# A change to a kernel

A Trainium2 kernel in raw Bass. Each change is traced through the code before it is run; then its result is given, and at the end why.

## The inputs

From the reference program:

~~~python
D_MODEL = 1024
BATCH = 1
SEQ = 128
DEPTH = 4
DEC_BATCH = 1
DEC_SEQ = 128
PAST_LEN = 128
GRID_W = 64
N_MIXERS = 3
N_A = (DEPTH + 2) // 3
N_B = (DEPTH + 1) // 3
N_C = DEPTH // 3
NORM_EPS = 1e-6
D_FF = 256 * ((8 * D_MODEL // 3 + 255) // 256)
FFN_CONV = 3
ML_D_IN = 2 * D_MODEL
ML_HEADS = 4
ML_DK = ML_D_IN // (2 * ML_HEADS)
ML_DV = ML_D_IN // ML_HEADS
ML_CONV = 3
ML_CHUNK = 128
HEAD_DIM = 64
SWA_HEADS = D_MODEL // HEAD_DIM
SWA_KV = SWA_HEADS // 4
SWA_WINDOW = 128
Q_BLOCK = 128
ROPE_BASE = 10000.0
NA_HEADS = D_MODEL // HEAD_DIM
NA_KH = 8
NA_KW = 16
NEG_INF = -1e30
kernel_name = 'hybrid_mlstm_swa_natten_diffusion_step'
~~~

The reference program's inputs, by name, type and shape:

~~~text
x_prompt: float32 [1, 128, 1024]
x_sample: float32 [1, 128, 1024]
state_mlstm_C: float32 [1, 2, 2, 4, 256, 512]
state_mlstm_n: float32 [1, 2, 2, 4, 256]
state_mlstm_m: float32 [1, 2, 2, 4]
cache_swa_k: float32 [1, 1, 4, 128, 64]
cache_swa_v: float32 [1, 1, 4, 128, 64]
cache_na_k: float32 [1, 1, 16, 128, 64]
cache_na_v: float32 [1, 1, 16, 128, 64]
c: float32 [1, 1024]
c_ctx: float32 [1024]
ada_w: float32 [4, 1024, 6144]
ada_b: float32 [4, 6144]
norm_w: float32 [4, 2, 1024]
final_norm_w: float32 [1024]
ffn_w_up: float32 [4, 1024, 5632]
ffn_conv_w: float32 [4, 3, 5632]
ffn_conv_b: float32 [4, 5632]
ffn_w_down: float32 [4, 2816, 1024]
ml_w_up: float32 [2, 1024, 4096]
ml_conv_w: float32 [2, 3, 2048]
ml_conv_b: float32 [2, 2048]
ml_w_qk: float32 [2, 2048, 2048]
ml_w_v: float32 [2, 2048, 2048]
ml_w_gate: float32 [2, 2048, 16]
ml_b_gate: float32 [2, 16]
ml_norm_w: float32 [2, 2048]
ml_skip: float32 [2, 2048]
ml_w_down: float32 [2, 2048, 1024]
swa_w_qkv: float32 [1, 1024, 1536]
swa_sink: float32 [1, 16]
swa_w_o: float32 [1, 1024, 1024]
na_w_qkv: float32 [1, 1024, 3072]
na_rpb: float32 [1, 16, 15, 31]
na_w_o: float32 [1, 1024, 1024]
~~~

## The kernel

This version passes the check below. Parts that the changes do not touch are left out, as marked.

~~~python
import math
import numpy as np
import concourse.bass as bass
import concourse.mybir as mybir
F32 = mybir.dt.float32
F32R = mybir.dt.float32r
ALU = mybir.AluOpType
ACT = mybir.ActivationFunctionType
AX_X = mybir.AxisListType.X
P = 128
D = 1024
DEPTH = 4
T = 128
NS = 2
TOK = NS * T
# ... lines 16 to 21 left out
MH = 4
# ... lines 23 to 45 left out
COL = {}
# ... lines 47 to 122 left out
def unit(u, nk):
    if nk == KD and u < 4 * nk:
        half, rest = divmod(u, 2 * nk)
        pair, rest = divmod(rest, nk)
        return pair, half * nk // 2 + rest // 2, rest % 2
    pair, rest = divmod(u, 2 * nk)
# ... lines 129 to 134 left out
        pair, k, rest = unit(u, w.shape[0] // P)
# ... lines 136 to 138 left out
def host_tile(tile, w):
    kind, i = tile[0], tile[1]
    j = ML_INDEX.get(i, 0)
    if kind == "ada":
        p, k = divmod(tile[2], ADA_PHASE)
        rows = w["ada_w"][i][k * P:(k + 1) * P]
# ... lines 145 to 172 left out
def host_arrays(w):
# ... lines 174 to 178 left out
    def put(name, a, rows=P):
        a = np.asarray(a, f)
        small[:rows, COL[name]:COL[name] + a.shape[1]] = a
    r = np.arange(P)
    put("ident", np.eye(P))
# ... lines 184 to 203 left out
    for j in range(2):
        small[0:MH, COL["m0"] + j] = w["state_mlstm_m"][0, j, 0]
        small[32:32 + MH, COL["m0"] + j] = w["state_mlstm_m"][0, j, 1]
# ... lines 207 to 211 left out
    ada_b[:, :, 0:NS] = w["ada_b"].reshape(DEPTH, 6, D)[:, MOD_SOURCE].reshape(DEPTH, 3, 4, 1, ADA_N).transpose(0, 2, 3, 1, 4)
# ... lines 213 to 228 left out
OUTPUTS = [("y_prompt", (1, T, D)), ("y_sample", (1, T, D)), ("new_C", (1, 2, 2, MH, DK, DV)),
           ("new_n", (1, 2, 2, MH, DK)), ("new_m", (1, 2, 2, MH)),
           ("swa_k", (1, 1, KV, T, HD)), ("swa_v", (1, 1, KV, T, HD)),
           ("na_k", (1, 1, NH, T, HD)), ("na_v", (1, 1, NH, T, HD))]
def build(nc, io):
    base = (nc.sbuf_base + 63) // 64 * 64
    KB = 1024
    def sb(name, cols, dt, at, rows=P):
        return nc.alloc_sbuf_tensor_at(name, [rows, cols], dt, offset=base + at)
# ... lines 238 to 243 left out
    rA, rB, rX, rT, rW = 88 * KB, 120 * KB, 152 * KB, 168 * KB, 184 * KB
# ... lines 245 to 249 left out
    v = sb("v", NS * DIN, F32, rB)
    ST = sb("ST", MH * TOK, F32, rB + 16 * KB)
# ... lines 252 to 255 left out
    E, Pw, Em, den = ([sb(f"{name}{b}", 2 * TOK, F32, stage_a[b] + 2 * KB * o) for b in range(2)]
                      for o, name in enumerate(("E", "Pw", "Em", "den")))
# ... lines 258 to 260 left out
    hn = sb("hn", NS * DV, F32, rW + 4 * KB)
# ... lines 262 to 265 left out
    wg_raw = sb("wg_raw", KI * 16, F32, rT)
    wg_hi = sb("wg_hi", KI * 16, F32R, rT + 1 * KB)
    wg_lo = sb("wg_lo", KI * 16, F32R, rT + 2 * KB)
    Q = sb("Q", KD * TOK, F32, rT)
    K = sb("K", KD * TOK, F32, rT + 8 * KB)
    t1 = [sb(f"t1_{b}", 2 * TOK, F32, rW + 2 * KB * b) for b in range(2)]
# ... lines 272 to 277 stand in the diff
    G_lo = sb("G_lo", 2 * NJ * TOK, F32R, rA + 22 * KB)
    qrow = sb("qrow", NS * D, F32, rA)
    krow = sb("krow", NS * D, F32, rA + 8 * KB)
    vrow = sb("vrow", NS * D, F32, rA + 16 * KB)
    rope_t = sb("rope_t", 512, F32, rA + 28 * KB)
    rope_u = sb("rope_u", 512, F32, rA + 30 * KB)
# ... lines 284 to 289 left out
    O_hi = sb("O_hi", KD * TOK, F32R, rW)
# ... lines 291 to 293 left out
    yrow = sb("yrow", NS * D, F32, rA + 8 * KB)
    at = 192 * KB
    def small_sb(name, cols, dt=F32, rows=P):
        nonlocal at
        t = sb(name, cols, dt, at, rows)
# ... lines 299 to 303 left out
    coef_a = small_sb("coef_a", KD * NS)
    coef_b = small_sb("coef_b", KD * NS)
    coef_g = [small_sb(f"coef_g{v}", KD * NS) for v in range(2)]
    cond = small_sb("cond", KD * NS)
    cond_wide = small_sb("cond_wide", KD * ADA_M)
    rstd = small_sb("rstd", NS)
    half_pow = small_sb("half_pow", NS)
    var = small_sb("var", NS)
    bn = small_sb("bn", NS * 6)
    mv = small_sb("mv", NS * 2)
    ccol = small_sb("ccol", NS * 36)
# ... lines 315 to 319 left out
    last_e = small_sb("last_e", 2 * MH)
# ... lines 321 to 328 left out
    ps = [nc.alloc_psum_tensor(f"ps{b}", [P, 512], F32) for b in range(8)]
    ACC, UP, ADA_PS, MISC = ps[0:4], ps[4:6], ps[6], ps[7]
    SCORES = (UP[1], MISC)
    def sc(name, k=0, n=1, rows=P, r0=0):
        return small[r0:r0 + rows, COL[name] + k:COL[name] + k + n]
    ident = small[:, COL["ident"]:COL["ident"] + P]
    def v3(ap, b):
        return ap.rearrange("p (a b) -> p a b", b=b)
    names = """raw0 raw1 raw2 raw3 hi_done lo_done half_used
        loads x_loaded cond_silu cond_zero cond_done ada_used misc_init
        adab_landed modb_done modT_mm modT_done
        sq_done sqa_done ssq_mm xvar_done pool_chain rstd_done rbc_mm hm_done hf_done hhi_done h_done x_done dve_link
# ... lines 341 to 347 stand in the diff
        cache_landed bias_landed row_a row_d row_k row_v roped tq_mm tq_a tq_d tk_mm tk_a tk_d kv_landed
        s_mm nm_done exp_done esink_in esink_done rsum_done pn_done pt_mm pt_a pt_d o_mm o_hi o_lo
        yt_mm yrow_a yrow_d y_landed""".split()
    S = {n: nc.alloc_semaphore(n) for n in names}
    raw_landed = [S[f"raw{r}"] for r in range(RAW)]
    def landed(eng, n):
# ... lines 354 to 389 left out
    def y_columns(g):
        return v3(yrow[:, :], D)[:, :, g * TOK:(g + 1) * TOK]
# ... lines 392 to 399 left out
    with nc.Block() as block:
# ... lines 401 to 412 left out
        def _(pe):
            def weights_stationary(n, chunk, k0, bank, first, last, norm=None):
                for h in range(2):
                    m = 2 * n + h
                    pe.wait_ge(S["lo_done"], m + 1)
                    for k in range(4):
                        if norm is not None and k % 2 == 0:
                            pe.wait_ge(S["h_done"], 4 * norm + 2 * h + k // 2 + 1)
                        for b in range(2):
                            c = slice(k * 256 + b * P, k * 256 + b * P + P)
# ... lines 423 to 427 left out
                            pe.matmul(out, w_hi, x_hi, start=st, stop=False, skip_group_check=True)
                            pe.matmul(out, w_hi, x_lo, start=False, stop=False, skip_group_check=True)
                            mm = pe.matmul(out, w_lo, x_hi, start=False, stop=en, skip_group_check=True)
                    mm.then_inc(S["half_used"], 1)
            def rows_stationary(n, chunk, first, last):
                for h in range(2):
                    m = 2 * n + h
                    pe.wait_ge(S["lo_done"], m + 1)
                    for s in range(NS):
# ... lines 437 to 476 left out
            def ada(i, g):
# ... lines 478 to 482 left out
                for j in range(4):
                    mm = pe.matmul(ADA_PS[32 * j:32 * j + ADA_M, 0:ADA_N], cond_wide[:, k * ADA_M:(k + 1) * ADA_M],
                                   raw[r % RAW][:, j * ADA_N:(j + 1) * ADA_N], start=k == 0, stop=k == ADA_PHASE - 1,
                                   skip_group_check=True)
# ... lines 487 to 492 left out
            def mod_rows(i, phase):
                pe.wait_ge(S["modb_done"], 3 * i + phase + 1)
                for b in range(4):
                    mm = pe.transpose(ADA_PS[:, b * P:(b + 1) * P], mod_b[:, b * P:(b + 1) * P], ident)
# ... lines 497 to 502 left out
            def square_sums(q):
                pe.wait_ge(S["sqa_done"], 3 * (q + 1))
                for s in range(NS):
                    pe.matmul(MISC[:, s:s + 1], sqa[:, s * T:(s + 1) * T], sc("ones"), start=s == 0, stop=False,
                              skip_group_check=True)
                for c in range(2):
                    pe.wait_ge(S["sq_done"], 5 * q + 4 + c)
                    for s in range(NS):
                        mm = pe.matmul(MISC[:, s:s + 1], sq[1][:, c * TOK + s * T:c * TOK + (s + 1) * T], sc("ones"),
                                       start=False, stop=c == 1, skip_group_check=True)
                mm.then_inc(S["ssq_mm"], 1)
            def roots(q):
                pe.wait_ge(S["rstd_done"], q + 1)
                for s in range(NS):
                    mm = pe.matmul(MISC[:, TOK + s * T:TOK + (s + 1) * T], rstd[:, s:s + 1].to_broadcast([P, P]), ident,
                                   start=s == 0, stop=s == 1, skip_group_check=True)
# ... lines 519 to 527 left out
            def mlstm(i):
                j = ML_INDEX[i]
                n0 = INDEX["ml_x", i, 0]
                for t in range(8):
                    pe.wait_ge(S["conv_done"], 8 * j + t + 1)
                    weights_stationary(n0 + t, both(H_hi, H_lo), 0, UP[t % 2], True, True,
# ... lines 534 to 537 left out
                for k in range(KI):
                    w_hi, w_lo = wg_hi[:, 16 * k:16 * k + 16], wg_lo[:, 16 * k:16 * k + 16]
                    a_hi, a_lo = both(A_hi, A_lo)(k)
                    pe.matmul(MISC[0:16, 0:TOK], w_hi, a_hi, start=k == 0, stop=False)
                    pe.matmul(MISC[0:16, 0:TOK], w_hi, a_lo, start=False, stop=False)
                    mm = pe.matmul(MISC[0:16, 0:TOK], w_lo, a_hi, start=False, stop=k == KI - 1)
# ... lines 544 to 546 left out
                for t in range(16):
                    if t % 2 == 0:
                        pe.wait_ge(S["qk_evac"], 8 * j + t // 2 + 1)
                    weights_stationary(n0 + t, both(B_hi, B_lo), 8 * (t % 2), UP[(t // 2) % 2], t % 2 == 0, t % 2 == 1)
# ... lines 551 to 553 left out
                for b in range(2):
                    for hs in range(4 * b, 4 * b + 4):
                        h, s = hs // 2, hs % 2
                        for c in range(2):
                            mm = pe.matmul(ACC[b][:, (hs % 4) * T:(hs % 4 + 1) * T], col(K, 2 * h + c, s),
                                           col(Q, 2 * h + c, s), start=hs % 4 == 0 and c == 0, stop=c == 1,
                                           skip_group_check=True)
                    mm.then_inc(S["st_mm"], 1)
                for b in range(2):
                    for c in range(4):
                        mm = pe.transpose(ACC[2 + b][:, c * P:(c + 1) * P], col(K, 4 * b + c, 0), ident)
                    mm.then_inc(S["st_mm"], 1)
                pe.wait_ge(S["row_dve"], ROW_DVE * j + ROW_C)
                for s in range(NS):
                    mm = pe.transpose(MISC[:, 36 * s:36 * s + 36], gc[0:36, s * T:(s + 1) * T], ident[0:36, 0:36])
                mm.then_inc(S["c_mm"], 1)
                n0 = INDEX["ml_v", i, 0, 0]
                for half in range(2):
                    if half == 0:
                        pe.wait_ge(S["st_evac"], 4 * (j + 1))
                    else:
                        pe.wait_ge(S["v_evac_a"], 4 * j + 2)
# ... lines 576 to 594 stand in the diff
                for h in range(MH):
                    values(i, j, h)
                    state(j, h)
                    fill(HEAD_FILL[i][h])
                    gate_z(max(1, 2 * h))
                    head_rows(j, h)
                    if h == 0 and i == 0:
                        mod_rows(i, 1)
                    if h + 1 == MH:
# ... lines 604 to 606 left out
                n0 = INDEX["ml_down", i, 0]
                def ready(half):
                    if half < 4:
                        pe.wait_ge(S["z_lo"], 2 + 8 * j + 2 * half + 2)
                for t in range(8):
# ... lines 612 to 638 stand in the diff
                          skip_group_check=True)
                for d in range(2):
                    for c in range(2):
                        o = 16 * j + (4 * d + h) * 2 + c
                        mm = pe.matmul(UP[0][:, (2 * d + 1) * T:(2 * d + 2) * T],
                                       sc("n0", o).to_broadcast([P, P]), state_queries(h, d)[:, c, :],
                                       start=False, stop=d == 1 and c == 1, skip_group_check=True)
                mm.then_inc(S["den_mm"], 1)
            def values(i, j, h):
                q = 4 * j + h
                n = INDEX["ml_C", i, h]
                pe.wait_ge(S["pt_done"], q + 1)
                pe.matmul(ACC[0][:, :], PT[:, h * TOK:h * TOK + T], v[:, h * DV:(h + 1) * DV], start=True, stop=True)
                pe.matmul(ACC[1][:, :], PT[:, h * TOK + T:(h + 1) * TOK], v[:, DIN + h * DV:DIN + (h + 1) * DV],
                          start=True, stop=False, skip_group_check=True)
                pe.wait_ge(S["qs_lo_done"], q + 1)
                for d in range(2):
                    m = 2 * n + d
                    pe.wait_ge(S["lo_done"], m + 1)
                    for c in range(2):
                        o = slice((2 * c + d) * T, (2 * c + d + 1) * T)
                        for a, w in ((qs_hi, spl_hi), (qs_hi, spl_lo), (qs_lo, spl_hi)):
                            mm = pe.matmul(ACC[1][:, :], a[:, o], w[m % SPL][:, c * DV:(c + 1) * DV], start=False,
                                           stop=d == 1 and c == 1 and a is qs_lo, skip_group_check=True)
                    mm.then_inc(S["half_used"], 1)
            def state(j, h):
# ... lines 665 to 676 left out
                for d in range(2):
                    mm = pe.matmul(MISC[0:1, d * DK:(d + 1) * DK], last_e[:, 2 * h + d:2 * h + d + 1],
                                   knat[:, h * DK:(h + 1) * DK], start=d == 0, stop=d == 1, skip_group_check=True)
                mm.then_inc(S["n_mm"], 1)
            def head_rows(j, h):
# ... lines 682 to 684 left out
                for f in range(4):
                    for s in range(NS):
                        o = ((f % 2) * 2 + s) * T
                        mm = pe.transpose(ACC[2 + f // 2][:, o:o + T], hn[:, s * DV + f * P:s * DV + (f + 1) * P], ident)
                mm.then_inc(S["ht_mm"], 1)
            def attention(i):
                a = i - 1
                nb = 4 if a == 0 else 8
                A, B = (ACC[0], ACC[1]), (UP[1], MISC)
# ... lines 694 to 697 left out
                def queries(hh, banks, rows, roped=None):
                    pe.wait_ge(S["row_a"], rows)
                    pe.wait_ge(S["row_d"], rows)
                    if roped:
                        pe.wait_ge(S["roped"], roped)
                    for b in range(2):
                        for p in range(4):
                            pr, s = 4 * hh + 2 * b + p // 2, p % 2
                            mm = pe.transpose(banks[b][:, p * T:(p + 1) * T],
                                              qrow[:, s * D + pr * P:s * D + (pr + 1) * P], ident)
                        mm.then_inc(S["tq_mm"], 1)
                def keys(hh):
                    for b, bank in enumerate((ACC[2], ACC[3], UP[0])):
                        for p in range(4):
                            blk, src = divmod(12 * hh + 4 * b + p, 3)
                            rows = cache[:, blk * P:(blk + 1) * P] if src == 2 else \
                                krow[:, src * nb * P + blk * P:src * nb * P + (blk + 1) * P]
                            mm = pe.transpose(bank[:, p * T:(p + 1) * T], rows, ident)
                        mm.then_inc(S["tk_mm"], 1)
                def scores(u):
# ... lines 718 to 722 left out
                    for p in range(4):
# ... lines 724 to 727 left out
                        mm = pe.matmul(SCORES[p // 2][:, (p % 2) * width:(p % 2 + 1) * width], q_,
                                       kT[r0:r0 + HD, blk * 3 * T + s * T:blk * 3 * T + s * T + width],
                                       start=p % 2 == 0, stop=p % 2 == 1, skip_group_check=True)
# ... lines 731 to 902 left out
            def ffn(i):
# ... lines 904 to 918 left out
                def ready(half):
                    if half < 6:
                        pe.wait_ge(S["glo_done"], NJ * i + min(2 * half + 2, NJ))
# ... lines 922 to 938 left out
            for g in range(4):
                pe.wait_ge(S["hm_done"], 4 * 2 * DEPTH + g + 1)
                for s in range(NS):
                    for c in range(2):
                        k = 2 * g + c
                        mm = pe.transpose(ACC[g][:, s * TOK + c * P:s * TOK + (c + 1) * P],
                                          yT[:, k * TOK + s * T:k * TOK + (s + 1) * T], ident)
                mm.then_inc(S["yt_mm"], 1)
        @block.scalar
        def _(act):
            def copy(out, in_, sem, scale=1.0):
                act.activation(out, in_, ACT.Copy, scale=scale).then_inc(S[sem], 1)
            def square(q, pair):
# ... lines 952 to 958 left out
                for c in range(parts):
# ... lines 960 to 963 left out
                    o = slice(c * 512 // parts, (c + 1) * 512 // parts)
# ... lines 965 to 981 left out
            def mlstm(i):
# ... lines 983 to 992 left out
                for t in range(8):
                    split_hi(act, n0 + t + 1)
                    tile_used(act, n0 + t)
                    copy(part(A_hi, t), UP[t % 2][:, :], "xm_hi")
                    for b in range(2):
                        w = COL["ml_conv_w"] + (3 * j + 1) * KI + 2 * t + b
                        c = COL["ml_conv_b"] + j * KI + 2 * t + b
                        act.activation(t1[t % 2][:, b * TOK:(b + 1) * TOK], UP[t % 2][:, b * TOK:(b + 1) * TOK],
# ... lines 1001 to 1009 left out
                for g in range(4):
                    split_hi(act, n0 + 2 * g + 1)
                    if g == 0:
                        act.wait_ge(S["gates_mm"], j + 1)
                        act.activation(g16[0:16, :], MISC[0:16, 0:TOK], ACT.Identity,
                                       bias=sc("b_gate", j, rows=16)).then_inc(S["g16_done"], 1)
                        act.wait_ge(S["g16_done"], j + 1)
                        if j:
                            act.wait_ge(S["row_dve"], ROW_DVE * j)
                        for k, (t, r) in enumerate([(gI, 0), (gF, 0), (gI, 32), (gF, 32)]):
                            act.dma_start(t[r:r + 4, :], g16[4 * k:4 * k + 4, :]).then_inc(S["rows_landed"], 16)
                    if g == 1:
                        act.wait_ge(S["row_dve"], ROW_DVE * j + ROW_ABS)
                        act.activation(gA[0:36, :], gA[0:36, :], ACT.Exp, scale=-1.0).then_inc(S["row_act"], 1)
                        act.wait_ge(S["row_act"], ROW_ACT * j + 1)
                        act.activation(gA[0:36, :], gA[0:36, :], ACT.Ln, bias=1.0).then_inc(S["row_act"], 1)
                    if g == 3:
                        act.wait_ge(S["row_dve"], ROW_DVE * j + ROW_G)
                        act.activation(RBW[0:36, :], RB[0:36, T:TOK], ACT.Exp,
                                       bias=sc("m0", j, rows=36)).then_inc(S["row_act"], 1)
                    split_hi(act, n0 + 2 * g + 2)
                    tile_used(act, n0 + 2 * g + 1)
                    copy(Q[:, g * 512:(g + 1) * 512], UP[g % 2][:, :], "qk_evac", scale=DK ** -0.5)
                n0 += 8
                for g in range(4):
                    split_hi(act, n0 + 2 * g + 1)
# ... lines 1036 to 1051 stand in the diff
                def z_silu(t):
                    tile_used(act, INDEX["ml_z", i, t])
                    act.wait_ge(S["z_mul"], 8 * j + t + 1)
                    act.activation(t1[t % 2][:, :], UP[t % 2][:, :], ACT.Silu).then_inc(S["z_silu"], 1)
                def z_hi(t):
                    act.wait_ge(S["z_mul"], 2 + 8 * j + t + 1)
                    copy(part(A_hi, t), part(XCS, t), "z_hi")
                def queries(h):
                    if h:
                        tile_used(act, INDEX["ml_C", i, h - 1])
                    copy(qs_hi[:, :], Q[:, 2 * h * TOK:(2 * h + 2) * TOK], "qs_hi_done")
# ... lines 1063 to 1067 left out
                act.wait_ge(S["pt_done"], 4 * (j + 1))
                act.wait_ge(S["qs2_done"], 4 * (j + 1))
# ... lines 1070 to 1080 left out
                for h in range(1, MH):
                    state(i, j, h)
                    if h + 1 < MH:
# ... lines 1084 to 1086 left out
                    if h + 1 < MH:
                        split_c(h + 1)
                    else:
                        split_hi(act, INDEX["ml_down", i, 0])
                    z_hi(2 * h)
                    z_silu(2 * h + 1)
                    z_hi(2 * h + 1)
# ... lines 1094 to 1099 stand in the diff
                for d in range(2):
                    for s in range(NS):
                        o = (2 * d + s) * T
                        act.activation(E[h % 2][:, o:o + T], E[h % 2][:, o:o + T], ACT.Exp,
# ... lines 1104 to 1110 stand in the diff
            def keys(j, h):
                q = 4 * j + h
                if h >= 2:
                    act.wait_ge(S["cn_mm"], 4 * q - 4)
                act.wait_ge(S["e_done"], 5 * q + 5)
                for d in range(2):
                    act.activation(kw[h % 2][:, d * DK:(d + 1) * DK], knat[:, h * DK:(h + 1) * DK], ACT.Identity,
                                   scale=last_e[:, 2 * h + d:2 * h + d + 1]).then_inc(S["kw_done"], 1)
            def state(i, j, h):
# ... lines 1120 to 1126 left out
                for d in range(2):
                    act.dma_start(io["new_C"][0, j, d, h].rearrange("(c p) v -> p c v", p=P),
                                  v3(c_stage[:, d * HALF:(d + 1) * HALF], DV)).then_inc(S["c_landed"], 16)
# ... lines 1130 to 1132 left out
                copy(n_out[0:1, :], MISC[0:1, :], "n_evac")
# ... lines 1134 to 1136 left out
            def attention(i):
# ... lines 1138 to 1145 left out
                def rows(t, hh, bank):
# ... lines 1147 to 1150 left out
                def keys(hh):
                    for b, bank in ((0, ACC[2]), (2, UP[0])):
# ... lines 1153 to 1176 left out
                def attended(u):
                    act.wait_ge(S["o_mm"], 8 * a + u + 1)
                    copy(out_pairs(O_hi, u // 2, u % 2), v3(UP[0][:, 0:TOK], T), "o_hi")
                if a == 0:
# ... lines 1181 to 1183 left out
                    for s in range(NS):
                        act.wait_ge(S["row_k"], s + 1)
                        copy(vrow[:, s * 512:(s + 1) * 512].rearrange("p (h e d) -> p h e d", e=2, d=HD),
                             ACC[s][:, 256:512].rearrange("p (h e d) -> p h e d", e=1, d=HD)
                             .to_broadcast([P, KV, 2, HD]), "row_v")
# ... lines 1189 to 1194 left out
                    rows(qrow, 0, UP[1])
# ... lines 1196 to 1309 left out
            act.activation(cond[:, :], sc("cond", 0, 2 * KD), ACT.Silu).then_inc(S["cond_silu"], 1)
# ... lines 1311 to 1315 left out
            for k, name in enumerate(("z_silu", "qk_evac")):
                act.activation(credit[0:1, 4 + k:5 + k], sc("ones", rows=1), ACT.Copy).then_inc(S[name], 2)
# ... lines 1318 to 1342 left out
        def _(dve):
# ... lines 1344 to 1378 left out
            def inverse_rms(q):
                link.wait()
                dve.wait_ge(S["ssq_mm"], q + 1)
                dve.tensor_scalar(var[:, :], MISC[:, 0:NS], 1.0, D * EPS, ALU.mult, ALU.add).then_inc(S["xvar_done"], 1)
# ... lines 1383 to 1419 left out
            def side_taps(dst, bank, blk, before, after, half_sem, half_base, done_sem):
# ... lines 1421 to 1424 left out
                for b, (d, p) in enumerate(views):
                    dve.scalar_tensor_tensor(d[:, :, 1:T], p[:, :, 0:T - 1], small[:, before + blk + b:before + blk + b + 1],
                                             d[:, :, 1:T], ALU.mult, ALU.add).then_inc(S[half_sem], 1)
# ... lines 1428 to 1435 left out
            def mlstm(i):
# ... lines 1437 to 1462 left out
                for g in range(4):
# ... lines 1464 to 1470 left out
                    if g == 2:
                        dve.wait_ge(S["row_act"], ROW_ACT * j + 2)
# ... lines 1473 to 1475 left out
                        def scan(dst, src, add, op, initial):
                            for r0, step in ((0, 1), (32, -1)):
                                for s in range(NS):
                                    o = slice(s * T, (s + 1) * T)
                                    rows = slice(r0, r0 + MH)
                                    other = gz[rows, 0:T] if add else src[rows, o][:, ::step]
                                    init = initial(r0, s)
                                    row(dve.tensor_tensor_scan(dst[rows, o][:, ::step], src[rows, o][:, ::step],
# ... lines 1484 to 1488 left out
                        scan(gG, gc, False, ALU.max,
                             lambda r0, s: sc("m0", j, rows=MH, r0=r0) if s else 0.0)
                        dve.wait_ge(S["xcs_done"], 2 + 8 * (j + 1))
                        row(dve.tensor_scalar(RB[0:36, 0:TOK], gG[0:36, :], -1.0, None, ALU.mult))
                        row(dve.scalar_tensor_tensor(RB[0:36, TOK:2 * TOK], gb[0:36, :], -1.0, gG[0:36, :],
                                                     ALU.mult, ALU.subtract))
# ... lines 1495 to 1497 left out
                        for r0, last in ((0, TOK + T - 1), (32, TOK)):
                            dve.tensor_scalar(m_out[r0:r0 + MH, :], RB[r0:r0 + MH, last:last + 1], -1.0, None,
                                              ALU.mult).then_inc(S["m_done"], 1)
                    split_lo(dve, n0 + 2 * g + 2)
                splits(n0 + 8, 8)
                for b in range(4):
                    dve.wait_ge(S["st_mm"], 4 * j + b + 1)
# ... lines 1505 to 1507 left out
                row(dve.tensor_copy(ccol[:, :], MISC[:, 0:72]))
                assert row.n == ROW_DVE * (j + 1)
                dve.wait_ge(S["st_evac"], 4 * (j + 1))
                for half in range(2):
                    n0 = INDEX["ml_v", i, half, 0]
                    for t in range(8):
                        split_lo(dve, n0 + t + 1)
                        h, step = divmod(8 * half + t, 4)
                        if step == 0:
                            arguments(j, h)
                        elif step == 2:
                            reciprocals(j, h)
                        elif step == 3:
                            scaled_queries(j, h)
                    tile_used(dve, n0 + 7)
                    for c in range(2):
                        o = DIN + half * 1024 + c * 512
                        dve.tensor_copy(v[:, o:o + 512], ACC[2 + c][:, :]).then_inc(S["v_evac_d"], 1)
                dve.wait_ge(S["xcs_done"], 2 + 8 * (j + 1))
                def z_mul(t):
                    dve.wait_ge(S["hc_done"], 4 * j + t // 2 + 1)
                    dve.wait_ge(S["z_silu"], 2 + 8 * j + t + 1)
                    dve.tensor_tensor(part(XCS, t), part(XCS, t), t1[t % 2][:, :], ALU.mult).then_inc(S["z_mul"], 1)
# ... lines 1531 to 1554 left out
                for h in range(1, MH):
                    head(i, j, h)
                    if h + 1 < MH:
                        queries(j, h + 1)
                    split_z(2 * h + 1)
                    if h + 1 == MH:
# ... lines 1561 to 1563 left out
                    if h + 1 < MH:
# ... lines 1565 to 1567 left out
                    z_lo(2 * h)
                    z_mul(2 * h + 1)
                    z_lo(2 * h + 1)
                    if h + 1 < MH:
                        split_z(2 * h + 2)
                mod_columns(i, 2)
# ... lines 1574 to 1589 stand in the diff
                own = den[h % 2]
                dve.wait_ge(S["den_mm"], q + 1)
                if h >= 2:
                    dve.wait_ge(S["pt_done"], q - 1)
                link(dve.scalar_tensor_tensor(own[:, :], UP[0][:, :], -1.0, Em[h % 2][:, :], ALU.mult, ALU.max))
                link.wait()
                link(dve.tensor_tensor(own[:, :], UP[0][:, :], own[:, :], ALU.max))
                link.wait()
                dve.reciprocal(own[:, :], own[:, :]).then_inc(S["den_done"], 1)
            def scaled_queries(j, h):
                q = 4 * j + h
                dve.wait_ge(S["den_done"], q + 1)
                for d in range(2):
                    ins = dve.tensor_tensor(state_queries(h, d), state_queries(h, d),
                                            den[h % 2][:, d * TOK + T:(d + 1) * TOK].unsqueeze(1).to_broadcast([P, 2, T]),
                                            ALU.mult)
                ins.then_inc(S["qs2_done"], 1)
            def queries(j, h):
                q = 4 * j + h
                dve.wait_ge(S["qs_hi_done"], q + 1)
                dve.tensor_tensor(qs_lo[:, :], Q[:, 2 * h * TOK:(2 * h + 2) * TOK], qs_hi[:, :].bitcast(F32),
                                  ALU.subtract).then_inc(S["qs_lo_done"], 1)
            def head(i, j, h):
# ... lines 1613 to 1615 left out
                for s in range(NS):
                    link(dve.bn_stats(bn[:, 6 * s:6 * s + 6], ACC[s][:, :]))
                link.wait()
                for s in range(NS):
                    ins = dve.bn_aggr(mv[:, 2 * s:2 * s + 2], bn[:, 6 * s:6 * s + 6])
                ins.then_inc(S["var_done"], 1)
                dve.wait_ge(S["root_done"], q + 1)
                dve.wait_ge(S["var_done"], q + 1)
                for s in range(NS):
                    dve.tensor_scalar(hn[:, s * DV:(s + 1) * DV], ACC[s][:, :], mv[:, 2 * s:2 * s + 1],
                                      rstd[:, s:s + 1], ALU.subtract, ALU.mult).then_inc(S["hn_done"], 1)
            def head_columns(j, h):
                q = 4 * j + h
                dve.wait_ge(S["ht_mm"], q + 1)
                for f in range(4):
                    k = 4 * h + f
                    o = slice(k * TOK, (k + 1) * TOK)
                    ins = dve.scalar_tensor_tensor(XCS[:, o], ACC[2 + f // 2][:, (f % 2) * TOK:(f % 2 + 1) * TOK],
                                                   sc("ml_norm_w", j * KI + k), XCS[:, o], ALU.mult, ALU.add)
                ins.then_inc(S["hc_done"], 1)
            def rope(t, c0, count):
# ... lines 1637 to 1641 left out
                tab = sc("sin", 0, 64).rearrange("p (f e w) -> p f e w", f=2, e=2)
                for f in range(2):
                    for e in range(2):
                        link(dve.tensor_tensor(uv[:, :, f, e, :], xv[:, :, f, 1 - e, :],
                                               tab[:, f, e, :].unsqueeze(1).to_broadcast([P, heads, 16]), ALU.mult))
                link(dve.tensor_tensor(v3(rope_t[:, 0:w], HD), v3(t[:, c0:c0 + w], HD),
                                       sc("cos", 0, 64).unsqueeze(1).to_broadcast([P, heads, HD]), ALU.mult))
                link.wait()
                dve.tensor_tensor(t[:, c0:c0 + w], rope_t[:, 0:w], rope_u[:, 0:w], ALU.add).then_inc(S["roped"], 1)
            def attention(i):
# ... lines 1652 to 1656 left out
                def rows(t, hh, bank):
# ... lines 1658 to 1664 left out
                def maxima(u):
# ... lines 1666 to 1669 left out
                    if s == 0 or a == 0:
                        for b in range(2):
                            link(dve.tensor_reduce(mx[:, 2 * b:2 * b + 2], v3(SCORES[b][:, 0:2 * width], width),
                                                   AX_X, ALU.max))
                    else:
                        for b in range(2):
                            sa, sp_ = v3(Sa[:, b * 512:(b + 1) * 512], TOK), v3(SCORES[b][:, :], TOK)
                            hd = 4 * g + 2 * b
                            link(dve.scalar_tensor_tensor(sa[:, :, 0:T], sp_[:, :, 0:T], HD ** -0.5,
                                                          v3(bias[:, hd * T:(hd + 2) * T], T), ALU.mult, ALU.add))
                            link(dve.tensor_scalar(sa[:, :, T:TOK], sp_[:, :, T:TOK], HD ** -0.5, None, ALU.mult))
# ... lines 1681 to 1689 left out
                    else:
                        dve.tensor_scalar(nm[:, :], mx[:, :], -1.0 if s else -HD ** -0.5, None,
                                          ALU.mult).then_inc(S["nm_done"], 1)
# ... lines 1693 to 1710 left out
                if a == 0:
# ... lines 1712 to 1714 left out
                    for s in range(NS):
                        dve.tensor_copy(
                            krow[:, s * 512:(s + 1) * 512].rearrange("p (h e d) -> p h e d", e=2, d=HD),
                            ACC[s][:, 0:256].rearrange("p (h e d) -> p h e d", e=1, d=HD)
                            .to_broadcast([P, KV, 2, HD])).then_inc(S["row_k"], 1)
# ... lines 1720 to 1882 left out
            for g in (1, 3):
                dve.wait_ge(S["yt_mm"], g + 1)
                dve.tensor_copy(y_columns(g), v3(ACC[g][:, :], TOK)).then_inc(S["yrow_d"], 1)
        @block.gpsimd
        def _(pool):
# ... lines 1888 to 1907 left out
            def norm(q, shift=True):
# ... lines 1909 to 1911 left out
                for g in range(4 if shift else 0):
                    pool.wait_ge(S["hm_done"], 4 * q + g + 1)
                    t = v3(hf[g % 2][:, :], T)
                    pool.tensor_tensor(t, t, coef_b[:, 4 * g:4 * g + 4].unsqueeze(2).to_broadcast([P, 4, T]),
                                       ALU.add).then_inc(S["hf_done"], 1)
            for i in range(DEPTH):
                norm(2 * i)
                if MIXER[i] == "mlstm":
                    j = ML_INDEX[i]
                    for t in range(8):
# ... lines 1922 to 1924 left out
                        pool.tensor_tensor(v3(XCS[:, t * 512:(t + 1) * 512], TOK), v3(ow[t % 2][:, :], TOK),
                                           skip.unsqueeze(2).to_broadcast([P, 2, TOK]),
                                           ALU.mult).then_inc(S["xcs_done"], 1)
                    for h in range(MH):
                        q = 4 * j + h
                        weights = v3(ST[:, h * TOK:(h + 1) * TOK], TOK)
                        pool.wait_ge(S["e_done"], 5 * q + 5)
                        if h >= 2:
                            pool.wait_ge(S["den_mm"], q - 1)
                        pool.tensor_tensor(v3(Pw[h % 2][:, :], TOK), v3(E[h % 2][:, :], TOK),
                                           weights.to_broadcast([P, 2, TOK]), ALU.mult).then_inc(S["p_done"], 1)
                        pool.wait_ge(S["den_done"], q + 1)
                        pool.wait_ge(S["den_mm"], q + 1)
                        chain(pool.tensor_tensor(Pw[h % 2][:, :], Pw[h % 2][:, :], den[h % 2][:, :], ALU.mult))
                        chain.wait()
                        pool.tensor_tensor(PT[:, h * TOK:(h + 1) * TOK], Pw[h % 2][:, 0:TOK], Pw[h % 2][:, TOK:2 * TOK],
                                           ALU.add).then_inc(S["pt_done"], 1)
                    for h in range(MH):
                        q = 4 * j + h
                        pool.wait_ge(S["var_done"], q + 1)
                        if q:
                            pool.wait_ge(S["hn_done"], 2 * q)
                        chain(pool.tensor_scalar(var[:, :], v3(mv[:, :], 2)[:, :, 1], 1.0, EPS, ALU.mult, ALU.add))
                        chain.wait()
                        pool.tensor_tensor(rstd[:, :], var[:, :], half_pow[:, :], ALU.pow).then_inc(S["root_done"], 1)
                else:
                    for u in range(8):
                        width = (1 + u % 2) * T
                        pool.wait_ge(S["rsum_done"], 8 * (i - 1) + u + 1)
                        ev = v3(Ea[u % 2][:, 0:4 * width], width)
                        pool.tensor_tensor(ev, ev, rsum[:, :].unsqueeze(2).to_broadcast([P, 4, width]),
                                           ALU.mult).then_inc(S["pn_done"], 1)
                norm(2 * i + 1)
                for j in range(NJ):
                    k = NJ * i + j
                    pool.wait_ge(S["sg_done"], k + 1)
                    pool.wait_ge(S["cv_done"], k + 1)
                    if k >= 2:
# ... lines 1963 to 1969 stand in the diff
    import concourse.bacc as bacc
    from concourse.bass_utils import run_bass_kernel_spmd
    nc = bacc.Bacc("TRN2", target_bir_lowering=False, num_devices=1, dynamic_dma_scratch_size=1024)
    arrays = {f"in_{k}": np.ascontiguousarray(a) for k, a in
              host_arrays({k: np.asarray(a) for k, a in inputs.items()}).items()}
    io = {}
    for k, a in arrays.items():
        io[k[3:]] = nc.dram_tensor(k, a.shape, F32, kind="ExternalInput").ap()
    for name, shape in OUTPUTS:
        io[name] = nc.dram_tensor(f"out_{name}", shape, F32, kind="ExternalOutput").ap()
# ... lines 1980 to 1982 left out
~~~

## The check

Each version is built for the chip and then run in the instruction-level simulator with its race detector on. The run must end, and the outputs must be finite and agree with the reference within bounds. A version can fail by a data race, a semaphore race, a deadlock, NaN or inf, wrong values, a read of memory that it has not written, or a refusal by the build. The simulator fills memory that was never written with NaN and refuses most reads of bytes that still belong to an earlier tile.

## Change 1, to the kernel above

~~~diff
--- before.py
+++ after.py
@@ -272,6 +272,8 @@
     ow = [sb(f"ow{b}", 2 * TOK, F32, rW + 4 * KB + 2 * KB * b) for b in range(2)]
     RB = sb("RB", 2 * TOK, F32, rW)
     RBW = sb("RBW", T, F32, rW + 2 * KB)
+    wide = [sb(f"wide{b}", 2 * T, F32, rW + 4 * KB + KB * b) for b in range(2)]
+    rows_out = nc.dram_tensor("rows_out", (2, 36, 2 * TOK + T), F32, kind="Internal").ap()
     tg, tv, sg, gt = ([sb(f"{name}{b}", 2 * TOK, F32, rX + 4 * KB * o + 2 * KB * b) for b in range(2)]
                       for o, name in enumerate(("tg", "tv", "sg", "gt")))
     G_hi = sb("G_hi", 2 * NJ * TOK, F32R, rA)
@@ -341,7 +343,7 @@
         xm_hi xm_lo t1_done conv_half conv_done xc_done xc_hi xc_lo xcs_done
         wg_landed wg_hi_done wg_done gates_mm g16_done rows_landed row_dve row_act c_mm
         qk_evac st_mm st_evac v_evac_a v_evac_d
-        bc_mm arg_done e_done em_done qs_done p_done den_mm den_done qs2_done qs_hi_done qs_lo_done pt_done var_done
+        rows_kept bc_even bc_odd arg_done e_done em_done qs_done p_done den_mm den_done qs2_done qs_hi_done qs_lo_done pt_done var_done
         root_done hn_done ht_mm hc_done kw_done cn_mm cn_evac n_mm n_evac c_landed n_landed m_done m_landed
         z_silu z_mul z_hi z_lo
         tg_done cg_half cg_done tv_done cv_half cv_done sg_done gt_done ghi_done glo_done
@@ -576,19 +578,14 @@
                         pe.wait_ge(S["v_evac_d"], 4 * j + 2)
                     for t in range(8):
                         h, step = divmod(8 * half + t, 4)
-                        if step == 0 and h != 2:
-                            state_rows(j, h)
                         rows_stationary(n0 + 8 * half + t, lambda k, s: both(A_hi, A_lo)(2 * t + k, s),
                                         t == 0, t == 7)
                         if step == 1:
                             denominators(j, h)
-                    if half == 0:
-                        state_rows(j, 2)
                 def gate_z(t):
                     pe.wait_ge(S["z_silu"], 8 * j + t + 1)
                     weights_stationary(INDEX["ml_z", i, t], both(H_hi, H_lo), 0, UP[t % 2], True, True)
                 pe.wait_ge(S["den_done"], 4 * (j + 1))
-                pe.wait_ge(S["em_done"], 8 * (j + 1))
                 gate_z(0)
                 pe.wait_ge(S["v_evac_a"], 4 * (j + 1))
                 pe.wait_ge(S["v_evac_d"], 4 * (j + 1))
@@ -612,27 +609,10 @@
                     project(n0, t, KI, both(A_hi, A_lo), ready)
                     if t == 2:
                         pe.wait_ge(S["n_evac"], MH * (j + 1))
-            def state_rows(j, h):
-                q = 4 * j + h
-                if h == 0:
-                    pe.wait_ge(S["row_dve"], ROW_DVE * (j + 1))
-                    pe.wait_ge(S["row_act"], ROW_ACT * (j + 1))
-                else:
-                    pe.wait_ge(S["den_done"], q)
-                    pe.wait_ge(S["em_done"], 2 * q)
-                    pe.wait_ge(S["qs_done"], q)
-                for d in range(2):
-                    r = slice(32 * d, 32 * d + MH)
-                    pe.matmul(UP[d][:, :], ident[r, 32 * d + h:32 * d + h + 1].to_broadcast([MH, P]), RB[r, :],
-                              start=True, stop=True)
-                for d in range(2):
-                    mm = pe.matmul(MISC[:, d * T:(d + 1) * T],
-                                   ident[0:36, 32 * d + h:32 * d + h + 1].to_broadcast([36, P]), RBW[0:36, :],
-                                   start=d == 0, stop=d == 1, skip_group_check=True)
-                mm.then_inc(S["bc_mm"], 1)
             def denominators(j, h):
                 q = 4 * j + h
-                pe.wait_ge(S["em_done"], 2 * q + 2)
+                if q:
+                    pe.wait_ge(S["den_done"], q)
                 pe.wait_ge(S["p_done"], q + 1)
                 pe.wait_ge(S["qs_done"], q + 1)
                 pe.matmul(UP[0][:, :], sc("ones").to_broadcast([P, P]), Pw[h % 2][:, :], start=True, stop=False,
@@ -1036,16 +1016,27 @@
                     split_hi(act, n0 + 2 * g + 2)
                     tile_used(act, n0 + 2 * g + 1)
                     copy(K[:, g * 512:(g + 1) * 512], UP[g % 2][:, :], "qk_evac")
+                    if g == 0:
+                        act.wait_ge(S["row_dve"], ROW_DVE * j + ROW_RB)
+                        act.wait_ge(S["row_act"], ROW_ACT * (j + 1))
+                        act.dma_start(rows_out[j, :, 0:2 * TOK], RB[0:36, :]).then_inc(S["rows_kept"], 16)
+                        act.dma_start(rows_out[j, :, 2 * TOK:2 * TOK + T], RBW[0:36, :]).then_inc(S["rows_kept"], 16)
                 act.wait_ge(S["m_done"], 2 * (j + 1))
                 for d in range(2):
                     act.dma_start(io["new_m"][0, j, d:d + 1, :].rearrange("a h -> h a"),
                                   m_out[32 * d:32 * d + MH, :]).then_inc(S["m_landed"], 16)
+                act.wait_ge(S["rows_kept"], 32 * (j + 1))
+                act.wait_ge(S["st_mm"], 4 * (j + 1))
+                for h in range(2):
+                    state_rows(j, h)
                 for half in range(2):
                     n0 = INDEX["ml_v", i, half, 0]
                     for t in range(8):
                         split_hi(act, n0 + t + 1)
                         if t % 4 == 0:
                             exps(j, 2 * half + t // 4)
+                        if half == 0 and t % 4 == 3:
+                            state_rows(j, 2 + t // 4)
                     tile_used(act, n0 + 7)
                     for c in range(2):
                         copy(v[:, half * 1024 + c * 512:half * 1024 + (c + 1) * 512], ACC[c][:, :], "v_evac_a")
@@ -1094,6 +1085,16 @@
                     if h + 1 < MH:
                         split_z(2 * h + 2)
                 project(INDEX["ml_down", i, 0], 8, KI, 2 * i + 1)
+            def state_rows(j, h):
+                q = 4 * j + h
+                if h >= 2:
+                    act.wait_ge(S["den_done"], q - 1)
+                    act.wait_ge(S["p_done"], q - 1)
+                    act.wait_ge(S["qs_done"], q - 1)
+                pair = rows_out[j, h:h + 33:32, :]
+                for t, o, w in ((E, 0, TOK), (Em, TOK, TOK), (wide, 2 * TOK, T)):
+                    act.dma_start(v3(t[h % 2][:, :], w), pair[:, o:o + w].unsqueeze(0).to_broadcast([P, 2, w])
+                                  ).then_inc(S[("bc_even", "bc_odd")[h % 2]], 16)
             def exps(j, h):
                 q = 4 * j + h
                 act.wait_ge(S["arg_done"], 2 * q + 2)
@@ -1104,7 +1105,7 @@
                                        bias=ccol[:, 36 * s + 32 * d + h:36 * s + 32 * d + h + 1]
                                        ).then_inc(S["e_done"], 1)
                 for d in range(2):
-                    act.activation(Em[h % 2][:, d * TOK:(d + 1) * TOK], UP[d][:, TOK:2 * TOK],
+                    act.activation(Em[h % 2][:, d * TOK:(d + 1) * TOK], Em[h % 2][:, d * TOK:(d + 1) * TOK],
                                    ACT.Exp).then_inc(S["em_done"], 1)
                 act.wait_ge(S["e_done"], 5 * q + 4)
                 copy(last_e[:, 2 * h:2 * h + 2], E[h % 2][:, T - 1:TOK + 1:TOK - T + 1], "e_done")
@@ -1574,16 +1575,14 @@
                 project(INDEX["ml_down", i, 0], 8, KI, 2 * i)
             def arguments(j, h):
                 q = 4 * j + h
-                dve.wait_ge(S["bc_mm"], q + 1)
-                if h >= 2:
-                    dve.wait_ge(S["p_done"], q - 1)
+                dve.wait_ge(S[("bc_even", "bc_odd")[h % 2]], 48 * (q // 2 + 1))
                 for d, mask in enumerate(("mask_f", "mask_b")):
-                    dve.tensor_tensor(v3(E[h % 2][:, d * TOK:(d + 1) * TOK], T), v3(UP[d][:, 0:TOK], T),
-                                      sc(mask, 0, T).unsqueeze(1).to_broadcast([P, NS, T]),
+                    rows = v3(E[h % 2][:, d * TOK:(d + 1) * TOK], T)
+                    dve.tensor_tensor(rows, rows, sc(mask, 0, T).unsqueeze(1).to_broadcast([P, NS, T]),
                                       ALU.add).then_inc(S["arg_done"], 1)
                 for d in range(2):
                     ins = dve.tensor_tensor(state_queries(h, d), state_queries(h, 1),
-                                            MISC[:, d * T:(d + 1) * T].unsqueeze(1).to_broadcast([P, 2, T]), ALU.mult)
+                                            wide[h % 2][:, d * T:(d + 1) * T].unsqueeze(1).to_broadcast([P, 2, T]), ALU.mult)
                 ins.then_inc(S["qs_done"], 1)
             def reciprocals(j, h):
                 q = 4 * j + h
@@ -1963,7 +1962,7 @@
                         pool.wait_ge(S["glo_done"], k - 1)
                     pool.tensor_tensor(gt[j % 2][:, :], sg[j % 2][:, :], tv[j % 2][:, :], ALU.mult).then_inc(S["gt_done"], 1)
             norm(2 * DEPTH, shift=False)
-ROW_ABS, ROW_C, ROW_G, ROW_DVE = 1, 8, 13, 15
+ROW_ABS, ROW_C, ROW_G, ROW_RB, ROW_DVE = 1, 8, 13, 14, 15
 ROW_ACT = 3
 MISC_INIT = 9
 def kernel(**inputs):
~~~

### Trace

1. Hunks in order.
- Buffers: `wide[0]`, `wide[1]`, 256 F32 columns each, at rW+4 KB and rW+5 KB; DRAM `rows_out` of (2, 36, 640).
- Semaphores: `bc_mm` goes; `rows_kept`, `bc_even`, `bc_odd` come.
- PE value loop: the `state_rows` calls and one `em_done` wait go.
- PE functions: `state_rows` goes with its waits on `row_dve`, `row_act`, `den_done`, `em_done` and `qs_done`; `denominators` swaps `em_done` for `den_done`.
- ACT K loop: two stores of RB and RBW at g=0. Then come waits on `rows_kept` and `st_mm`, and `state_rows` for h=0,1; h=2,3 follow at t=3 and t=7 of half 0.
- ACT `state_rows`: three broadcast loads per head.
- ACT `exps`: Em becomes in place.
- DVE `arguments`: reads E and `wide` instead of UP and MISC.
- Constant `ROW_RB` = 14.

2. Is 14 the right row? ROW_C is 8. The gG scan makes 2×2 = 4 rows, giving 12. The first RB write is 13, which matches ROW_G, and the second is 14. The ccol copy is 15, as `assert row.n == ROW_DVE * (j + 1)` demands. For j=1 the wait is 29, also after the second RB write. RBW is the third `row_act` step, and `ROW_ACT * (j + 1)` waits for it. Both stores therefore read finished bytes. Their sources, partitions 0:36, were written over exactly 0:36.

3. Could ACT block at K g=0? It has already passed ROW_G at Q g=3. Row 14 needs gb and gG, plus `xcs_done`, which was met before row 13. No printed line makes row 14 need a later ACT step.

4. Shapes and content. `rows_out[j, h:h+33:32, :]` with h=0 takes rows 0 and 32; with h=3 it takes 3 and 35, stop 36, inside 36. The slice is [2, w], then [1, 2, w], then [128, 2, w].
- E receives columns 0:256, so E[:, d·256...] holds RB row 32d+h, first half, which is what UP[d][:, 0:TOK] held.
- Em receives 256:512, as UP[d][:, TOK:2*TOK] did.
- `wide` receives 512:640 in two blocks of 128, where MISC[:, d*T...] was.

The values agree. The DMA sides are F32 in SBUF and DRAM with a contiguous last dimension. A repeated source is allowed; each destination element is named once.

5. DRAM order. The loads read what the stores wrote, and the Trainium skill (DMA: Bandwidth & Descriptors) says a shared queue does not order these. ACT waits `rows_kept` ≥ 32(j+1), and each layer's two stores add 32. The full count means both landed.

6. Can the `bc` waits be met by other increments? Even heads: q=0 waits 48, q=2 waits 96, q=4 waits 144, q=6 waits 192. Odd heads: q=1 waits 48, q=3 waits 96, q=5 waits 144. The h=2 loads are issued only after `den_done` ≥ q-1 = 1, and DVE reaches that only past its own wait of 48. For h=3, `den_done` ≥ 2 lies past the odd wait. Between layers, ACT's waits on the new layer's `row_dve` put DVE past all older waits. Three loads on one count are harmless, because only the full 48 is awaited.

7. Overwriting E, Em and wide for h=2. E[0]'s readers are DVE's mask add, the exps and `last_e` on ACT, and the pool product. `p_done` ≥ 1 follows the pool's wait on `e_done` ≥ 5, the fifth increment being the `last_e` copy itself. Em[0] is read by the first DVE step of `reciprocals`, ended before `den_done` 1. wide[0] is read by the two multiplies before `qs_done` 1. The three waits cover all three buffers; h=3 is the same with 2.

8. First writes for h=0,1. `wide` sits on `ow`. Pool's last `ow` reads raise `xcs_done` to 2+8(j+1), DVE awaits that before row 13, and ACT awaits row 14. `hn` shares rW+4 KB to rW+8 KB, but DVE writes it only in `head`, after the fourth `arguments`; `t1` and RB share rW, and `z_silu` writes `t1` after ACT's own `rows_kept` wait. E and Em lie at `stage_a`, whose line is left out. The printed wait is `st_mm` ≥ 4(j+1), which follows PE's reads of B, K and Q for the scores. Whether anything else lived there, such as a row buffer read by the later `c_mm` transpose, cannot be seen. Such row buffers are live beside B and K through the K loop, so they could not share those bytes.

9. Does dropping `em_done` on PE leave DVE reading Em early? `reciprocals` awaits `den_mm` q+1. PE awaited `p_done` q+1, pool awaited `e_done` 5q+5, and that increment is on the ACT copy issued after both Em activations. ACT is strict FIFO by the Trainium skill's PSUM page. The kernel also marks groups by their last instruction, as `ins.then_inc(S["qs_done"], 1)` does, so Em is complete. The in-place Em activation follows `arg_done`, hence DVE's wait for all 48.

10. PSUM. `denominators` writes UP[0]. For q=0 the last reader is the K evacuation on ACT, which precedes exps(0) and so `p_done` 1. For q≥1 `den_done` ≥ q follows DVE's last read of UP[0]. ACT no longer reads UP here. gate_z(0) on UP[0] keeps its `den_done` ≥ 4(j+1) wait. UP[1]'s last reader, K g=3, is behind the same chain. MISC: ccol was the last read, and the next printed PE writes there follow `den_done`, later in DVE's stream. The lost PE waits on `row_dve` and `row_act` guarded only RB and RBW reads and MISC.

11. Deadlock by hand. ACT at t=3 holds for `den_done` 1. DVE gives it at t=2, needing split_lo(n0+3), whose high part ACT issued at t=2, and `den_mm` 1. PE gives `den_mm` 1 after t=1, needing `p_done` 1 from exps(0) at t=0. Nothing there needs ACT beyond t=3. At t=7 ACT holds for `den_done` 2: DVE t=6, PE after t=5 with `den_done` 1 and `p_done` 2, pool from exps(1) at t=4, arguments(1) from `bc_odd` 48, already issued. Half 1: exps(2) awaits arguments(2), fed by loads issued at t=3. For h=3 the loads are issued at t=7. The earlier `st_mm` wait needs PE only through its score work and its transposes of K, whose printed inputs ACT has evacuated. No cycle appears.

12. Operands. DVE adds a mask onto E in place over identical addresses, and `wide` with the queries starts at partition 0, so both inputs share a quadrant. A net of two semaphores is added; the full list stays below the 256 on the core, of which some are reserved.

13. Weighing. Every printed hazard closes. The riskiest access is the early DMA into E and Em over `stage_a`, closed against PE readers by `act.wait_ge(S["st_mm"], 4 * (j + 1))`, with the layout itself unseen. The recycling of the pairs is closed by the three waits in `state_rows`. The forecast is that this version passes; a data race at `stage_a` is the main remaining doubt.

Verdict before the run: it passes the check (chance of passing: 82 in 100).

### Result

The version passed the check. It also gave the right result on a Trainium2 chip.

## Why change 1 passed

A near version failed with a semaphore race:

~~~text
SemaphoreRace: DVE (I-18304) waits for semaphore $155 bc_landed >= 48, which can be met by Activation (I-15387) (incremented it to 16), Activation (I-15388) (incremented it to 32), Activation (I-15389) (incremented it to 48) and also by Activation (I-15390) (incremented it to 64), Activation (I-15391) (incremented it to 80), Activation (I-15392) (incremented it to 96): on hardware the wait may pass after either.
~~~

From that version to this one:

~~~diff
--- before.py
+++ after.py
@@ -344,5 +344,5 @@
         wg_landed wg_hi_done wg_done gates_mm g16_done rows_landed row_dve row_act c_mm
         qk_evac st_mm st_evac v_evac_a v_evac_d
-        rows_kept bc_landed arg_done e_done em_done qs_done p_done den_mm den_done qs2_done qs_hi_done qs_lo_done pt_done var_done
+        rows_kept bc_even bc_odd arg_done e_done em_done qs_done p_done den_mm den_done qs2_done qs_hi_done qs_lo_done pt_done var_done
         root_done hn_done ht_mm hc_done kw_done cn_mm cn_evac n_mm n_evac c_landed n_landed m_done m_landed
         z_silu z_mul z_hi z_lo
@@ -1095,5 +1095,5 @@
                 for t, o, w in ((E, 0, TOK), (Em, TOK, TOK), (wide, 2 * TOK, T)):
                     act.dma_start(v3(t[h % 2][:, :], w), pair[:, o:o + w].unsqueeze(0).to_broadcast([P, 2, w])
-                                  ).then_inc(S["bc_landed"], 16)
+                                  ).then_inc(S[("bc_even", "bc_odd")[h % 2]], 16)
             def exps(j, h):
                 q = 4 * j + h
@@ -1576,5 +1576,5 @@
             def arguments(j, h):
                 q = 4 * j + h
-                dve.wait_ge(S["bc_landed"], 48 * (q + 1))
+                dve.wait_ge(S[("bc_even", "bc_odd")[h % 2]], 48 * (q // 2 + 1))
                 for d, mask in enumerate(("mask_f", "mask_b")):
                     rows = v3(E[h % 2][:, d * TOK:(d + 1) * TOK], T)
~~~

The version could most easily have broken at the count of the broadcast loads. ACT issues `state_rows` for h=0 and h=1 back to back, three DMAs each, with nothing between the heads. With one `bc_landed`, the near version's DVE wait for 48 could be met by I-15387 to I-15389 or by I-15390 to I-15392, which the message lists. Those are likely the loads of head 0 and head 1.

The rule is on the skill's DMA page: two DMAs in flight that share a semaphore can fill each other's count, so each in-flight slot needs its own. Here `S[("bc_even", "bc_odd")[h % 2]]` splits the pairs, and `48 * (q // 2 + 1)` counts three loads of 16 per head of one parity.

Within a parity, the next three loads follow `act.wait_ge(S["den_done"], q - 1)`. For h=2 of the first mLSTM layer that is 1. DVE raises it in `reciprocals(j, 0)`, after its own `bc_even` wait in `arguments(j, 0)`, so no later load can meet that wait. Across layers, ACT's `ROW_DVE * j + ROW_RB` wait holds the new loads behind DVE's older waits. The same `den_done`, `p_done` and `qs_done` waits keep a refill off E, Em and `wide` while they are read.

The trace in hindsight. The forecast was right. Step 6 decided it: even waits 48, 96, 144, 192, each met only by its own parity's loads. Its odd list stops at 144; q=7 waits 192.

A statement in step 10 is false. It says that for q≥1 `den_done` ≥ q follows DVE's last read of UP[0]. At q=4, the first head of the second mLSTM layer, `den_done` ≥ 4 was reached in the first layer, and UP[0] has been used since, last by that layer's K evacuation on ACT. The conclusion stands, because that evacuation precedes `exps(j, 0)` and so `p_done` 5, the same argument as for q=0. Step 10's "MISC: ccol was the last read" holds for the reads before PE's next writes in `state`; ACT's `copy(n_out[0:1, :], MISC[0:1, :], "n_evac")` comes after those writes.

Step 8 rested on the left-out `stage_a` line, and its last sentence was a guess about the row buffers. The simulator pass settles that doubt for the checker; the chip run shows a right result there.

To carry over. When on-chip broadcasts become DMA loads in flight together for two buffers, check that, where the consumer waits for one buffer's loads at a time, each buffer's loads have their own semaphore, and that the next loads on it are issued only after the consumer has passed its earlier wait, or after the loads which that wait counts have landed.
